# A change to a kernel

A Trainium2 kernel in raw Bass. Each change is traced through the code before it is run; then its result is given, and at the end why.

## The inputs

From the reference program:

~~~python
D_MODEL = 1024
BATCH = 1
SEQ = 512
DEPTH = 1
MEM_LEN = 256
POOL_WINDOWS = (2, 4, 8, 16)
POOL_GROUPS = 4
POOL_GROUP_DIM = D_MODEL // 8
POOL_DIM = POOL_GROUPS * POOL_GROUP_DIM
MLA_HEADS = 8
QK_NOPE_DIM = 128
QK_ROPE_DIM = 64
V_HEAD_DIM = 128
Q_LORA_RANK = 384
KV_LORA_RANK = 256
MLA_V_DIM = MLA_HEADS * V_HEAD_DIM
ROPE_THETA = 10000.0
Q_BLOCK = 128
XATTN_HEADS = 4
XATTN_HEAD_DIM = 128
XATTN_DIM = XATTN_HEADS * XATTN_HEAD_DIM
N_BRANCHES = 3
IN_SPLIT_SIZES = (POOL_DIM, Q_LORA_RANK, KV_LORA_RANK, QK_ROPE_DIM, XATTN_DIM, N_BRANCHES * D_MODEL)
D_IN = sum(IN_SPLIT_SIZES)
N_GROUPS = 4
EXPERTS_PER_GROUP = 8
N_EXPERTS = N_GROUPS * EXPERTS_PER_GROUP
TOP_K = 2
D_EXPERT = D_MODEL // 4
MOE_BLOCK = 128
RMS_EPS = 1e-6
NEG_INF = -1e30
DEPTH_2 = 2
HEAD_DIM = 64
A_Q_HEADS = 8
A_KV_HEADS = 2
WINDOW = 128
B_HEADS = 8
WIN_ROWS = 8
WIN_COLS = 16
QCOLS = 16
KCOLS = QCOLS + WIN_COLS
C_Q_HEADS = 8
C_KV_HEADS = 2
A_Q = A_Q_HEADS * HEAD_DIM
BRANCH_WIDTH = A_Q
def setup_inputs(seed=0):
    out = dict(first_inputs(seed))
    for name, value in second_inputs(seed + 1).items():
        if name != "x":
            out[name + "_2"] = value
    return out
def setup_inputs(seed=0):
    import zlib
    import numpy as np
    out = dict(_drawn_inputs(seed))
    spreads = {}
    factors = {'gate_b': 3.481,
     'q_norm_g': 3.494,
     'mem_norm_g': 3.924,
     'b_router_group': 5.914,
     'b_router_expert': 4.364,
     'ffn1_norm_2': 4.73,
     'mix_norm_2': 8.0,
     'sink_a_2': 8.0,
     'rpb_b_2': 6.037,
     'qnorm_c_2': 8.0,
     'knorm_c_2': 8.0,
     'ffn2_norm_2': 4.974,
     'final_norm_2': 2.728}
    for name, (base, spread) in spreads.items():
        noise = np.random.default_rng([zlib.crc32(name.encode()), seed]).standard_normal(out[name].shape)
        drawn = base * np.exp(spread * noise) if base else spread * noise
        out[name] = __import__('jax').numpy.asarray(drawn.astype(out[name].dtype))
    for name, factor in factors.items():
        out[name] = (out[name] * factor).astype(out[name].dtype)
    return out
~~~

## The kernel

This version passes the check below. Parts that the changes do not touch are left out, as marked.

~~~python
import math
from contextlib import ExitStack, contextmanager
import numpy as np
import concourse.bass as bass
from concourse import mybir
F32 = mybir.dt.float32
F32R = mybir.dt.float32r
I32 = mybir.dt.int32
ALU = mybir.AluOpType
ACT = mybir.ActivationFunctionType
AX = mybir.AxisListType
P = 128
# ... lines 13 to 15 left out
META = 16
L = SEQ + META
MEM = 256
HALF = L // 2
BANK = 512
# ... lines 21 to 23 left out
GRID_W = 64
# ... lines 25 to 41 left out
ACC_T, ACC_O = 2, 3
# ... lines 43 to 65 left out
class Tally:
# ... lines 67 to 70 left out
    def now(self, name):
        value = self.n.get(name, 0)
        for register, per in self.open:
            if per.get(name, 0):
                value = register * per[name] + value
        return value
# ... lines 77 to 89 left out
    def loop(self, eng, times, first=0, **per):
        per = {(("acc", int(k[3:])) if k.startswith("acc") else k): v for k, v in per.items()}
        assert per["panel"] % 2 == 0, "a loop's body takes panels from both slots alike"
        before = dict(self.n)
# ... lines 94 to 104 left out
def flat(ap):
    return ap.rearrange("p a b -> p (a b)")
# ... lines 107 to 114 left out
PAIRED_LOOP = dict(panel=6, acc0=4, acc1=2, acc2=2, acc3=6, q=2, raw=2, tab0=2, tab1=2, p_max=20, p_scores=20,
                   p_turned=20, p_exp=20, p_copied=10, p_inverse=10, p_spread=4, parts=4)
# ... lines 117 to 119 left out
LAYER_LOOP = dict(panel=188, acc0=57, acc1=52, acc2=59, acc3=78, gate=24, h=24, hid=44, layer=1, merged=8, normed=24, q=10, raw=16, squares=5,
                  sums=3, tab0=4, tab1=4, table=2, p_max=108, p_scores=108, p_turned=108, p_exp=108, p_copied=54, p_inverse=54,
# ... lines 122 to 130 left out
class Step:
    def __init__(self, M, scores, lo, hi, turns, values, scale, mode="plain", table=None, head=None,
                 opens=False, closes=False, to=None, sink=None):
        self.M, self.scores, self.lo, self.hi, self.turns, self.values = M, scores, lo, hi, turns, values
        self.scale, self.mode, self.table, self.head = scale, mode, table, head
        self.opens, self.closes, self.to, self.sink = opens, closes, to, sink
class Pair:
    def __init__(self, M, query, keys, n, tiles, out, table=None, sink=None, opens=True, closes=True, to=None, late=False):
        self.M, self.query, self.keys, self.n, self.tiles, self.out = M, query, keys, n, tiles, out
        self.table, self.sink, self.opens, self.closes, self.to, self.late = table, sink, opens, closes, to, late
class Shape:
    def __init__(self, wide, slots, stride, tiles, scale):
        self.wide, self.slots, self.stride, self.tiles, self.scale = wide, slots, stride, tiles, scale
# ... lines 144 to 153 left out
def build(nc, mem, x, meta, positions, tables, g1, g2, tab, w8, w11, wexp, y, rows_in, rows_out):
    ctx = ExitStack()
    def sb(name, shape, dt=F32):
        return ctx.enter_context(nc.sbuf_tensor(name, shape, dt))
    def sem(name):
        return ctx.enter_context(nc.semaphore(name))
    with ctx:
        X = sb("X", [P, DC, L])
        at = nc.sbuf_base
        h_hi = sb("h_hi", [P, DC, L], F32R)
        e_h_hi = nc.alloc_sbuf_tensor_at("e_h_hi", [P, 2 * W_COLS], F32, offset=at)
        at = nc.sbuf_base
        h_lo = sb("h_lo", [P, DC, L], F32R)
        e_h_lo = nc.alloc_sbuf_tensor_at("e_h_lo", [P, 2 * W_COLS], F32, offset=at)
        at = nc.sbuf_base
        hid_hi = sb("hid_hi", [P, HID, L], F32R)
        e_hid_hi = nc.alloc_sbuf_tensor_at("e_hid_hi", [P, PARTS * W_COLS], F32, offset=at)
        at = nc.sbuf_base
        hid_lo = sb("hid_lo", [P, HID, L], F32R)
        e_hid_lo = nc.alloc_sbuf_tensor_at("e_hid_lo", [P, HID * L], F32, offset=at)
        merged = sb("merged", [P, DC, L])
        raw = sb("raw", [P, 2, WIDE * P])
        at = nc.sbuf_base
        w_hi = sb("w_hi", [P, 2, WIDE * P], F32R)
        e_w_hi = nc.alloc_sbuf_tensor_at("e_w_hi", [P, W_COLS], F32, offset=at)
        at = nc.sbuf_base
        w_lo = sb("w_lo", [P, 2, WIDE * P], F32R)
        e_w_lo = nc.alloc_sbuf_tensor_at("e_w_lo", [P, W_COLS], F32, offset=at)
        qb = sb("qb", [P, 4, L])
        kb = sb("kb", [P, 2, L])
        vb = sb("vb", [P, 2, 5, P])
        s_all = sb("s_all", [P, 4 * BANK])
        s_sb = s_all[:, 0:(AHEAD + 1) * 5 * P].rearrange("p (a c) -> p a c", c=5 * P)
        p_all = sb("p_all", [P, 2 * 2 * 3 * P])
        pT = p_all[:, 0:2 * 5 * P].rearrange("p (a b c) -> p a b c", a=2, b=5)
        t32 = sb("t32", [P, 3, L])
        cs = sb("cs", [P, 2, L])
        aux = sb("aux", [P, 2, 864])
        masks = sb("masks", [P, COLUMNS["band"][1]])
        const = sb("const", [P, RESIDENT])
        p1 = sb("p1", [P, N_G1])
        p2 = sb("p2", [P, N_G2])
        weigh = sb("weigh", [P, 2 * 2 + 2 * 2 + 3 * 2])
        sinks = sb("sinks", [P, 8 + 2 + 1])
        stat = sb("stat", [P, 2, AHEAD + 1])
        share = sb("share", [P, 2 * 4])
        q_root = sb("q_root", [P, 2 * 17])
        ps = ctx.enter_context(nc.psum_tensor("ps", [P, 2 * N_ACC, BANK], F32))
        def table(name):
            return const[:, COLUMNS[name][0]:COLUMNS[name][0] + COLUMNS[name][1]]
        ident, ones, pairs = table("ident"), table("ones"), table("pairs")
        route_at = COLUMNS["rising"][0]
        n_route = COLUMNS["before"][0] + P - route_at
        def route_table(name):
# ... lines 208 to 215 left out
        aux_flat = flat(aux[:, :, :])
# ... lines 217 to 236 left out
        q_ready = sem("q_ready")
# ... lines 238 to 241 left out
        p_scores = sem("p_scores")
        p_max = sem("p_max")
        p_exp = sem("p_exp")
        p_turned = sem("p_turned")
# ... lines 246 to 291 left out
        def acc_flat(b):
            return ps[:, 2 * b:2 * b + 2, :].rearrange("p a c -> p (a c)")
        def rows_of_head(h):
            return slice(64 * h, 64 * h + 64)
        def grouped_pairs(kind):
            windowed = kind == "a"
            pairs = []
            for j in range(4):
                for i in range(4):
# ... lines 301 to 303 left out
                    pairs.append(Pair(
                        P, lambda h, j=j, i=i: qb[rows_of_head(h), j, META + P * i:META + P * (i + 1)],
                        [(lambda h, lo=META + P * k, hi=META + min(P * (k + 2), P * j1): kb[rows_of_head(h), 0, lo:hi],
# ... lines 307 to 310 left out
                        sink=(lambda h, j=j: 4 * h + j) if windowed else None, opens=i == 0, closes=i == 3, to=j,
                        late=j == 3))
            last = 1 if windowed else 4
            n = P * last
            pairs.append(Pair(
                4 * META, lambda h: aux_flat[rows_of_head(h), META_QUERIES:META_QUERIES + P],
                [(lambda h, lo=META + P * k, hi=META + min(P * (k + 2), n): kb[rows_of_head(h), 0, lo:hi], P * k)
# ... lines 318 to 320 left out
                sink=(lambda h: 8 + h) if windowed else None, to="meta", late=True))
# ... lines 322 to 324 left out
        def blocked_pairs():
            pairs = []
            for b in range(4):
                cols = slice(BLOCK_FROM[b], BLOCK_FROM[b] + KEY_COLS)
                table = lambda h, b=b: aux[:, h, TABLE_COLS * BLOCK_TYPE[b]:TABLE_COLS * (BLOCK_TYPE[b] + 1)]
                pairs.append(Pair(
# ... lines 331 to 333 left out
                    TABLE_COLS, [2 * b, 2 * b + 1, META_TILE],
                    lambda h, bank, b=b: in_blocks(ps[rows_of_head(h), bank, :])[:, :, WIN_COLS * b:WIN_COLS * (b + 1)],
                    table=table, opens=b == 0, closes=b == 3, to="grid"))
            pairs.append(Pair(
                META, lambda h: qb[rows_of_head(h), 0, 0:P], [(lambda h: kb[rows_of_head(h), 0, 0:META], 0)], META,
# ... lines 339 to 351 stand in the diff
                return p_all[:, n * (2 * (t % 2) + h):n * (2 * (t % 2) + h + 1)]
            return (aux_flat if t % 2 else p_all)[:, n * h:n * (h + 1)]
        def top_of(t, h):
            return weigh[:, 2 * (t % 2) + h:2 * (t % 2) + h + 1]
        def total_of(t, h):
# ... lines 357 to 359 left out
        def root_of(t, h):
            return q_root[:, 2 * t + h:2 * t + h + 1]
# ... lines 362 to 368 left out
        v_blocks = flat(t32[:, 1:3, :])[:, 0:8 * P]
        def mla_steps():
            steps = []
            for half in range(2):
                for i in range(4):
                    n = P * (i + 1)
                    tok = slice(P * i, n)
                    steps.append(Step(
# ... lines 377 to 379 left out
                        192 ** -0.5, "mask", masks[:, SEQ - n:SEQ], opens=i == 0, closes=i == 3, to=half))
            return steps
        def mem_steps():
            steps = []
            for hd in range(2):
                for i in range(4):
                    steps.append(Step(
                        P, [(qb[:, hd, P * i:P * (i + 1)], kb[:, hd, 0:MEM], 0)], 0, MEM, [0, P],
                        [(P * i, 0, P, [vb[:, hd, j, :] for j in range(2)], True, True)],
                        128 ** -0.5, opens=i == 0, closes=i == 3, to=hd))
            return steps
        def stretch(tile, at, n=E_COLS):
# ... lines 392 to 404 left out
        indices = flat(cs[:, :, :]).bitcast(I32)
# ... lines 406 to 430 left out
        def _(pe):
# ... lines 432 to 482 left out
            def attention(steps):
                pe.wait_ge(q_ready, T.next("q"))
                def scores(t):
                    s, b = steps[t], take(t % 2)
                    out = acc_flat(b)
                    last_of = {col: i for i, (_, _, col) in enumerate(s.scores)}
                    seen = set()
                    for i, (lhs, rhs, col) in enumerate(s.scores):
                        ins = pe.matmul(out[0:s.M, col:col + rhs.shape[-1]], lhs, rhs,
                                        start=col not in seen, stop=last_of[col] == i)
                        seen.add(col)
                    ins.then_inc(acc_full[b], 1)
                def turn(t):
                    s = steps[t]
                    pe.wait_ge(probs_ready, T.next("probs"))
                    take(ACC_T)
                    out = acc_flat(ACC_T)
                    for m, col in enumerate(s.turns):
                        ins = pe.transpose(out[:, P * m:P * (m + 1)], s_sb[:, t % (AHEAD + 1), col:col + P], ident)
                    ins.then_inc(acc_full[ACC_T], 1)
                def sum_values(t):
                    s = steps[t]
                    pe.wait_ge(acc_free[ACC_T], turned[t] + 1)
                    if s.opens:
                        take(ACC_O)
                    out = acc_flat(ACC_O)
                    for col, row, n, tiles, starts, stops in s.values:
                        for m, v in enumerate(tiles):
                            ins = pe.matmul(out[:, col:col + n], v, pT[:, t % 2, m, row:row + n],
                                            start=starts and m == 0, stop=stops and m == len(tiles) - 1)
                    if s.closes:
                        ins.then_inc(acc_full[ACC_O], 1)
                turned = {}
                for t in range(AHEAD):
                    scores(t)
                for t in range(len(steps)):
                    if t + AHEAD < len(steps):
                        scores(t + AHEAD)
                    turn(t)
                    turned[t] = T.now(("acc", ACC_T))
                    if t:
                        sum_values(t - 1)
                sum_values(len(steps) - 1)
            def paired_attention(pairs, shape, begun=None):
                scored, turned, exped = T.now("p_max"), T.now("p_turned"), T.now("p_exp")
                copied, inverted = T.now("p_copied"), T.now("p_inverse")
                for b in (0, 1, ACC_T):
# ... lines 530 to 545 stand in the diff
                    s = pairs[t]
                    pe.wait_ge(p_exp, exped + 2 * t + h + 1)
                    if shape.wide and h:
                        pe.wait_ge(p_copied[0], copied + t + 1)
                    elif t:
                        pe.wait_ge(p_copied[1 if shape.wide else h], copied + t)
                    for m in range(len(s.tiles)):
                        ins = pe.transpose(turned_of(shape, h)[:, P * m:P * (m + 1)],
                                           slot_of(shape, t, h)[:, P * m:P * (m + 1)], ident)
                    ins.then_inc(p_turned, 1)
                def values(t):
# ... lines 557 to 562 left out
                    for m, tile in enumerate(s.tiles):
                        for h in range(2):
                            pe.matmul(s.out(h, 2 * ACC_O), vb_flat[:, P * tile + 64 * h:P * tile + 64 * h + 64],
                                      p_tiles(shape, t, h)[:, P * m:P * m + s.M], start=m == 0, stop=m == last)
                    pe.wait_ge(p_inverse, inverted + t + 1)
                    for h in range(2):
                        ins = pe.matmul(s.out(h, 2 * ACC_O + 1), inverse_of(t, h).to_broadcast([P, 64]), ident[:, 0:s.M],
                                        start=True, stop=True)
                    if s.closes:
                        ins.then_inc(acc_full[ACC_O], 1)
# ... lines 573 to 580 stand in the diff
                    if begun is not None and t == 0:
                        pe.wait_ge(q_ready, T.next("q"))
                    turn(t, 0)
                    if shape.wide and t:
                        values(t - 1)
# ... lines 586 to 591 stand in the diff
                T.next("parts", sum(s.closes for s in pairs))
                if begun is not None:
                    T.next("q")
            def merge(n, o_at, deep, written=None):
                chunks = 2 * BRANCH_CHUNKS if deep else BRANCH_CHUNKS
                acts = [pair(hid_hi, hid_lo, o_at + k, n) for k in range(chunks)]
                written = written or (acc_free[ACC_O], T.now(("acc", ACC_O)) + 1)
# ... lines 599 to 612 left out
            def out_proj(n):
                ready = (merged_ready, T.now("merged"))
# ... lines 615 to 618 left out
            def normed():
                base = T.now("h")
                T.next("h", DC)
                return (h_ready, base)
            for first, n, of in ((0, SEQ, x_squares), (DC, MEM, mem_squares)):
                b = take()
                for c in range(DC):
                    pe.wait_ge(squares, first + c + 1)
# ... lines 627 to 630 left out
            mn = [(flat(hid_hi[:, 0:4, :])[:, MEM * k:MEM * (k + 1)], flat(hid_lo[:, 0:4, :])[:, MEM * k:MEM * (k + 1)])
# ... lines 632 to 641 left out
            mem_written = (acc_free[ACC_O], T.now(("acc", ACC_O)) + 1)
# ... lines 643 to 652 left out
            pe.wait_ge(h_ready, T.now("h"))
# ... lines 654 to 669 left out
            mla_written = (acc_free[ACC_O], T.now(("acc", ACC_O)) + 1)
# ... lines 671 to 674 left out
            pe.wait_ge(h_ready, T.now("h"))
# ... lines 676 to 868 left out
            def mixer():
                ready = normed()
                tiles = token_tiles(True)
                for kind in "abc":
                    rot = table("rot64")
                    if kind == "b":
                        with T.loop(pe, 2, **PAIRED_LOOP):
                            for c in range(2):
# ... lines 877 to 887 left out
                                pe.wait_ge(q_ready, T.next("q"))
                                paired_attention(blocked_pairs(), BLOCKED_B)
                    else:
# ... lines 891 to 923 left out
                        pe.wait_ge(q_ready, T.next("q"))
                        paired_attention(grouped_pairs(kind), GROUPED_A if kind == "a" else GROUPED_C,
                                         lambda: turn_values(aux_flat, tiles, ACC_O))
                    merge(L, O4, False, (parts_ready, T.now("parts")))
# ... lines 928 to 936 left out
        def _(act):
# ... lines 938 to 951 left out
            def root(b, out, n, of):
                act.activation(out, acc(b, n), ACT.Sqrt, bias=table("eps"), scale=1.0 / of).then_inc(acc_free[b], 1)
# ... lines 954 to 964 left out
            def attention(steps):
                act_of = {}
                def exps(t):
# ... lines 968 to 971 left out
                    top, total = stat[0:s.M, 0, at:at + 1], stat[0:s.M, 1, at:at + 1]
                    out = s_sb[0:s.M, at, s.lo:s.hi + (s.sink is not None)]
                    if s.mode == "plain":
                        act.activation(out, acc_flat(b)[0:s.M, s.lo:s.hi], ACT.Exp, bias=top,
                                       scale=s.scale, accum_out=total).then_inc(acc_free[b], 1)
                    else:
                        act.activation(out, out, ACT.Exp, bias=top,
                                       accum_out=total).then_inc(exp_done, 1)
                def turned(t):
                    s = steps[t]
                    full(ACC_T)
                    n = len(s.turns)
                    out = ps[:, 2 * ACC_T:2 * ACC_T + 2, :].rearrange("p a c -> p (a c)")[:, 0:n * P]
                    out = out.rearrange("p (m q) -> p m q", q=P)[:, :, 0:s.M]
                    act.activation(pT[:, t % 2, 0:n, 0:s.M], out, ACT.Copy).then_inc(acc_free[ACC_T], 1)
                exps(0)
                for t, s in enumerate(steps):
                    if t + 1 < len(steps):
                        exps(t + 1)
                    turned(t)
                    if s.closes:
                        T.acc(ACC_O)
            def paired_attention(pairs, shape):
                base, turned = T.now("p_max"), T.now("p_turned")
                def exp(t, h):
                    s = pairs[t]
                    act.wait_ge(p_max, base + 2 * t + h + 1)
                    if shape.wide and 2 * t + h > 2:
                        act.wait_ge(p_turned, turned + 2 * t + h - 2)
                    top, total = top_of(t, h)[0:s.M], total_of(t, h)[0:s.M]
                    out = slot_of(shape, t, h)[0:s.M, 0:s.n + (s.sink is not None)]
                    if shape.wide:
                        act.activation(out, scores_of(shape, t, h)[0:s.M, 0:s.n], ACT.Exp, bias=top,
                                       scale=root_of(t, h)[0:s.M], accum_out=total).then_inc(p_exp, 1)
                    else:
                        act.activation(out, out, ACT.Exp, bias=top, scale=-1.0, accum_out=total).then_inc(p_exp, 1)
                def keep(t):
                    s = pairs[t]
                    act.wait_ge(p_turned, turned + 2 * t + 2)
                    n = len(s.tiles)
                    out = p_tiles(shape, t, 1).rearrange("p (m q) -> p m q", q=P)[:, 0:n, 0:s.M]
                    src = turned_of(shape, 1)[:, 0:n * P].rearrange("p (m q) -> p m q", q=P)[:, :, 0:s.M]
                    act.activation(out, src, ACT.Copy).then_inc(p_copied[1], 1)
                def keep_inverse(t):
                    n = BANK if pairs[t].to != "meta" else pairs[t].M
                    full(ACC_O)
                    act.activation(spread[:, 0:n], ps[:, 2 * ACC_O + 1, 0:n], ACT.Copy).then_inc(p_spread, 1)
                for h in range(2):
# ... lines 1020 to 1029 stand in the diff
                T.next("p_turned", 2 * len(pairs))
            def merge(n, deep, branch=None):
                with T.loop(act, 2, **(MERGE8 if deep else MERGE4)) as i:
                    def gate(d):
                        b, k = last_of_panel()
# ... lines 1035 to 1038 left out
                        else:
                            col = G1["gate_b"] + DC * branch + d
                            act.activation(s_sb[:, d % 2, 0:n], t32[:, d % 2, 0:n], ACT.Sigmoid,
                                           bias=p1[:, bass.ds(i * 4 + col, 1)]).then_inc(gate_ready, 1)
# ... lines 1043 to 1058 left out
            act.dma_start(cs[:, 0, 0:SEQ].bitcast(I32), positions.to_broadcast([P, SEQ])).then_inc(rest_in, 16)
            act.dma_start(masks[:, 0:SEQ], tables[:, causal:causal + SEQ]).then_inc(rest_in, 16)
            act.wait_ge(const_in, 2 * 16)
            for c in range(DC):
                if c % 4 == 0:
                    act.wait_ge(x_in[c // 4], 16)
                act.activation(x_squares[:, SEQ * c:SEQ * (c + 1)], X[:, c, META:L], ACT.Square).then_inc(squares, 1)
# ... lines 1066 to 1124 left out
            act.activation(token_root, ps[:, 2 * b, 0:4], ACT.Sqrt, bias=table("eps"), scale=1.0 / D).then_inc(acc_free[b], 1)
# ... lines 1126 to 1128 left out
            act.activation(z, z, ACT.Exp).then_inc(exp_done, 1)
            T.next("exp")
            for t in range(4):
# ... lines 1132 to 1134 left out
                act.activation(h_rows[t], acc_flat(t), ACT.Copy, scale=token_root[:, t:t + 1]).then_inc(acc_free[t], 1)
# ... lines 1136 to 1138 left out
            def keep_rows(s):
# ... lines 1140 to 1142 left out
                act.activation(y_rows[s % 2], acc_flat(2), ACT.Copy).then_inc(y_row, 1)
# ... lines 1144 to 1163 left out
            for t in range(4):
                first = picked[0][t]
                act.wait_ge(picked_in[t], 32)
                act.activation(first, first, ACT.Copy, scale=share[:, t:t + 1]).then_inc(weighed, 1)
# ... lines 1168 to 1172 left out
            def sum_root():
                b, k = full()
                act.activation(as_acc(t32[:, 1, :], L), acc(b, L), ACT.Sqrt, scale=1.0 / D).then_inc(acc_free[b], 1)
# ... lines 1176 to 1201 left out
            def mixer(layer):
                for kind in "abc":
                    if kind != "b":
                        at = COLUMNS["cos_" + kind][0]
                        act.dma_start(flat(cs[:, :, :]), tables[:, at:at + 2 * L]).then_inc(table_in, 16)
# ... lines 1207 to 1219 left out
                    else:
# ... lines 1221 to 1226 left out
                        def query_root(j):
                            b, k = full()
                            if j == 3:
                                act.activation(q_root[0:4 * META, 32:34], ps[0:4 * META, 2 * b, 8:10], ACT.Sqrt,
                                               bias=table("eps")[0:4 * META], scale=1.0 / 64)
                            act.activation(q_root[:, 8 * j:8 * j + 8], ps[:, 2 * b, 0:8], ACT.Sqrt,
                                           bias=table("eps"), scale=1.0 / 64).then_inc(acc_free[b], 1)
# ... lines 1234 to 1265 left out
            for b in range(N_ACC):
                act.wait_ge(src_ready, T.next("src"))
                for c in (2 * b, 2 * b + 1):
                    act.activation(last_squares(c), X[:, c, :], ACT.Square).then_inc(squares, 1)
# ... lines 1270 to 1283 left out
        def _(ve):
# ... lines 1285 to 1291 left out
            def settle():
                ve.drain()
            def rows(ap, n):
                return as_acc(ap, n)
            def two_parts(hi, lo, value, signal):
                ve.tensor_scalar(hi, value, 1.0, None, ALU.mult)
                settle()
                ve.tensor_tensor(lo, value, hi.bitcast(F32), ALU.subtract).then_inc(signal, 1)
# ... lines 1300 to 1316 left out
            def add_square(n, src):
                settle()
                tmp, total = t32[:, 1:2, 0:n], merged[:, 0:1, 0:n]
# ... lines 1320 to 1376 left out
            def turn_sum(v, tmp, n, outs, cos=None):
                ve.tensor_tensor(v, v, cs[:, 0, 0:n] if cos is None else cos, ALU.mult)
                settle()
                for r, out in outs:
                    ve.tensor_tensor(out, v[r], tmp[r], ALU.add)
            low, high = slice(0, 64), slice(64, 128)
            def attention(steps, kind, base=0):
                def first(t):
                    s = steps[t]
                    at = t % (AHEAD + 1)
                    b, k = full(t % 2)
                    firsts[t] = (b, k)
                    scores, out = acc_flat(b)[0:s.M], s_sb[0:s.M, at, :]
                    stat_max = stat[0:s.M, 0, at:at + 1]
                    if s.mode == "plain":
                        ve.tensor_reduce(stat_max, scores[:, s.lo:s.hi], AX.X, ALU.max)
                        settle()
                        ve.tensor_scalar(stat_max, stat_max, -s.scale, None, ALU.mult).then_inc(max_ready, 1)
                        return
                    ve.scalar_tensor_tensor(out[:, s.lo:s.hi], scores[:, s.lo:s.hi], s.scale, s.table,
                                            ALU.mult, ALU.add).then_inc(acc_free[b], 1)
                    settle()
                    ve.tensor_reduce(stat_max, out[:, s.lo:s.hi], AX.X, ALU.max, negate=True).then_inc(max_ready, 1)
                def second(t):
# ... lines 1401 to 1405 left out
                    else:
                        ve.wait_ge(exp_done, T.next("exp"))
                    total = stat[0:s.M, 1, at:at + 1]
                    ve.reciprocal(total, total)
                    settle()
                    out = s_sb[0:s.M, at, s.lo:s.hi]
                    ve.tensor_scalar(out, out, total, None, ALU.mult).then_inc(probs_ready, 1)
                    skip(ACC_T)
                def finish(s):
                    b, k = full(ACC_O)
                    o = acc_flat(b)
                    where = {"mla": base * 2 + s.to, "mem": base * 2 + (MEM_O + s.to)}[kind]
                    at = (slice(None), bass.ds(where, 1), slice(0, SEQ))
                    src = o[:, 0:BANK].rearrange("p (c q) -> p c q", c=1)
                    two_parts(hid_hi[at], hid_lo[at], src, acc_free[ACC_O])
                firsts = {}
                for t in range(AHEAD):
                    first(t)
                for t in range(len(steps)):
                    second(t)
                    if t + AHEAD < len(steps):
                        first(t + AHEAD)
                    if t and steps[t - 1].closes:
                        finish(steps[t - 1])
                finish(steps[-1])
            def paired_attention(pairs, shape, where, begun=None, later=None):
                scored, turned, exped, kept = T.now("p_scores"), T.now("p_turned"), T.now("p_exp"), T.now("p_spread")
                def first(t, h):
                    s = pairs[t]
                    ve.wait_ge(p_scores, scored + 2 * t + h + 1)
                    scores, top = scores_of(shape, t, h)[0:s.M, 0:s.n], top_of(t, h)[0:s.M]
                    if shape.wide:
                        ve.tensor_reduce(top, scores, AX.X, ALU.max, negate=True)
                        settle()
                        ve.tensor_tensor(top, top, root_of(t, h)[0:s.M], ALU.mult).then_inc(p_max, 1)
                        return
                    if t > 1:
                        ve.wait_ge(p_turned, turned + 2 * t + h - 3)
                    out, least = slot_of(shape, t, h)[0:s.M], 3.0e38
                    if s.sink is not None:
                        least = sinks[0:s.M, s.sink(h):s.sink(h) + 1]
                        ve.tensor_copy(out[:, s.n:s.n + 1], least)
                    else:
                        ve.memset(out[:, s.n:s.n + 1], 0.0)
                    ve.tensor_tensor_reduce(out[:, 0:s.n], scores, s.table(h), -shape.scale, least, ALU.add, ALU.min,
                                            top).then_inc(p_max, 1)
                def invert(t):
                    s = pairs[t]
                    ve.wait_ge(p_exp, exped + 2 * t + 2)
                    at, to = 4 + 2 * (t % 2), 8 + 2 * (t % 3)
                    ve.reciprocal(weigh[0:s.M, to:to + 2], weigh[0:s.M, at:at + 2]).then_inc(p_inverse, 1)
                def keep(t):
                    s = pairs[t]
                    ve.wait_ge(p_turned, turned + 2 * t + 1)
                    n = len(s.tiles)
                    out = p_tiles(shape, t, 0).rearrange("p (m q) -> p m q", q=P)[:, 0:n, 0:s.M]
                    src = turned_of(shape, 0)[:, 0:n * P].rearrange("p (m q) -> p m q", q=P)[:, :, 0:s.M]
                    ve.tensor_copy(out, src).then_inc(p_copied[0], 1)
                def weigh_out(t):
                    n = BANK if pairs[t].to != "meta" else pairs[t].M
# ... lines 1466 to 1472 left out
                    at, src = where(pairs[t].to)
                    two_parts(hid_hi[at], hid_lo[at], src, parts_ready)
                closed = []
                for h in range(2):
                    first(0, h)
# ... lines 1478 to 1490 stand in the diff
                        weigh_out(t - 1)
                last = len(pairs) - 1
                if pairs[last - 1].closes:
                    finish(last - 1)
# ... lines 1495 to 1498 left out
                for name in ("p_scores", "p_turned", "p_exp"):
                    T.next(name, 2 * len(pairs))
                T.next("p_spread", len(closed))
            def merge(n, deep, first, into):
                with T.loop(ve, 2, **(MERGE8 if deep else MERGE4)) as i:
                    def gate(d):
                        b, k = full()
                        if first:
# ... lines 1507 to 1510 left out
                        return b, k, T.now("gate")
                    def up(d, g):
# ... lines 1513 to 1521 left out
                        ve.tensor_tensor(merged[at], merged[at], tmp, ALU.add).then_inc(gate_used, 1)
# ... lines 1523 to 1533 left out
            def add_to_x(n, d, factor=1.0, cols=slice(0, L), b=None):
                b, k = full(b)
                x_d = X[:, bass.ds(d, 1), cols]
# ... lines 1537 to 1540 left out
                if factor == 1.0:
                    ve.tensor_tensor(x_d, x_d, src, ALU.add).then_inc(acc_free[b], 1)
                else:
                    ve.scalar_tensor_tensor(x_d, src, factor, x_d, ALU.mult, ALU.add).then_inc(acc_free[b], 1)
            def x_seq(c):
                return X[:, c, META:L]
            def x_all(c):
                return X[:, c, :]
            def route():
                per, width = 4, N_GROUPS + PER_GROUP
                def wide4(ap, n):
                    return ap.unsqueeze(2).to_broadcast([P, per, n])
                def same(ap, n):
                    return ap.unsqueeze(1).to_broadcast([P, per, n])
# ... lines 1555 to 1607 left out
                ve.wait_ge(exp_done, T.next("exp"))
# ... lines 1609 to 1621 left out
                for slot, one in enumerate((one_1, one_2)):
                    for j in range(N_GROUPS):
                        at = picks[:, per * EXPERTS * slot:per * EXPERTS * (slot + 1)]\
                            .rearrange("p (t n) -> p t n", t=per)[:, :, PER_GROUP * j:PER_GROUP * (j + 1)]
                        ve.tensor_tensor(at, one, one_g[:, :, j:j + 1].to_broadcast([P, per, PER_GROUP]), ALU.mult)
                settle()
                ve.tensor_tensor(t32[:, 2, 0:per * EXPERTS], picks[:, 0:per * EXPERTS], picks[:, per * EXPERTS:], ALU.add)\
                  .then_inc(counts_ready, 1)
                tt(s_12, p_1, p_2, ALU.add)
# ... lines 1631 to 1643 left out
                for more in range(2, SEQ // CAP):
                    ve.scalar_tensor_tensor(over, cnt, float(more * CAP), over, ALU.is_gt, ALU.add)
                    settle()
                ve.tensor_tensor_scan(upto, ones[:, 0:EXPERTS], over, 0.0, ALU.mult, ALU.add)
                settle()
                tt(delta, upto, over, ALU.subtract)
                ve.tensor_scalar(delta, delta, float(CAP), float((EXPERTS - 1) * CAP), ALU.mult, ALU.add)
                settle()
                tt(delta, delta, route_table("rows_of"), ALU.subtract)
                def every(ap):
                    return ap.unsqueeze(1).to_broadcast([P, per, EXPERTS])
# ... lines 1655 to 1657 left out
                tt(at, at, every(route_table("rows_of")), ALU.add)
                ve.tensor_tensor(D, ranks, D, ALU.add).then_inc(acc_free[b], 1)
                settle()
                two = both.rearrange("p (s n) -> p s n", s=2)
                tt(two, picks.rearrange("p (s n) -> p s n", s=2), D.unsqueeze(1).to_broadcast([P, 2, per * EXPERTS]), ALU.mult)
                reduce(rows, both.rearrange("p (s e) -> p s e", e=EXPERTS), ALU.add)
                def in_steps(ap, n):
                    return ap.unsqueeze(2).to_broadcast([P, 2 * per, n])
                def same_all(ap, n):
                    return ap.unsqueeze(1).to_broadcast([P, 2 * per, n])
                ids = route_table("ids")
                tt(past, in_steps(rows, STEPS + 1), same_all(route_table("steps"), STEPS + 1), ALU.is_ge)
                reduce(step_of, past[:, :, 1:STEPS], ALU.add)
                ve.scalar_tensor_tensor(column_of, step_of, -float(P), rows, ALU.mult, ALU.add)
# ... lines 1672 to 1677 left out
                tt(at_most, upto.unsqueeze(1).to_broadcast([P, OVERFLOW, EXPERTS]),
                   route_table("rising").unsqueeze(2).to_broadcast([P, OVERFLOW, EXPERTS]), ALU.is_le)
                reduce(owner, at_most, ALU.add)
                ve.tensor_scalar(owner, owner, float(PARTS * P), None, ALU.mult)
                b, k = full()
                ve.tensor_scalar(index, ps[:, 2 * b, 0:2 * STEPS], NONE, None, ALU.add).then_inc(acc_free[b], 1)
                settle()
                ve.tensor_copy(row_index, index).then_inc(rows_ready, 1)
                tt(w_rows, owner.unsqueeze(2).to_broadcast([P, OVERFLOW, PARTS]),
                   route_table("w_row").unsqueeze(1).to_broadcast([P, OVERFLOW, PARTS]), ALU.add)
# ... lines 1688 to 1702 left out
                        lo_part(c, uses[c])
                return write
            for s in acc_free:
                ve.sem_inc(s, 1)
            ve.sem_inc(gate_used, 2)
            ve.memset(s_all[:, :], 0.0)
            ve.memset(weigh[:, :], 1.0)
            ve.memset(q_root[:, :], 1.0)
            ve.memset(aux[:, 1, SEQ:], 0.0)
            ve.memset(merged[:, :, :], 0.0)
            ve.wait_ge(const_in, 2 * 16)
            def parts_of(n, src, gain, hi, lo, in_):
                def lo_part(c):
                    ve.wait_ge(normed_hi, uses[c])
                    ve.tensor_tensor(lo(c), t32[:, 2 * (c % 2), 0:n], hi(c).bitcast(F32), ALU.subtract).then_inc(h_ready, 1)
                uses = []
# ... lines 1719 to 1748 left out
            ve.tensor_scalar(turns, ang, 1.0 / two_pi, big, ALU.mult, ALU.add)
# ... lines 1750 to 1752 left out
            for part in (c1, c2, c3):
                ve.scalar_tensor_tensor(ang, turns, -part, ang, ALU.mult, ALU.add)
# ... lines 1755 to 1758 left out
            ve.scalar_tensor_tensor(r, turns, math.pi / 2, ang, ALU.add, ALU.add)
# ... lines 1760 to 1763 left out
            with T.loop(ve, 2, **MEM_LOOP) as g:
# ... lines 1765 to 1773 left out
                ve.drain().then_inc(q_ready, 1)
# ... lines 1775 to 1793 left out
            ve.tensor_tensor(qb[:, 3, 0:SEQ], qb[:, 3, 0:SEQ], t32[:, 2, 0:SEQ], ALU.add).then_inc(sums_ready, 1)
# ... lines 1795 to 1802 left out
            with T.loop(ve, MLA_PAIRS, **MLA_LOOP) as g:
# ... lines 1804 to 1810 left out
                ve.drain().then_inc(q_ready, 1)
# ... lines 1812 to 1867 left out
            def take_x(s, to):
                ve.wait_ge(x_turned, s + 1)
                ve.tensor_copy(x_cols[to], acc_flat(0)).then_inc(x_ready, 1)
# ... lines 1871 to 1901 left out
            for t in range(4):
                first, second = picked[0][t], picked[1][t]
                ve.wait_ge(weighed, t + 1)
                ve.scalar_tensor_tensor(first, second, share[:, 4 + t:5 + t], first, ALU.mult, ALU.add).then_inc(summed, 1)
# ... lines 1906 to 1910 left out
            def next_chunk(d, gain):
                settle()
                ve.tensor_scalar(t32[:, 2 * (d % 2), :], X[:, d, :], p_of(gain, d), None, ALU.mult).then_inc(normed_chunk, 1)
# ... lines 1914 to 1921 left out
            def ffn(gain, finish=False):
                for g in range(GROUPS):
                    T.turn = 0
                    def unit(j, c, first=False):
# ... lines 1926 to 1931 left out
                        ve.wait_ge(silu_ready, T.now("hid"))
# ... lines 1933 to 1967 left out
            def mixer():
# ... lines 1969 to 1973 left out
                for kind in "abc":
                    if kind == "b":
                        with T.loop(ve, 2, **PAIRED_LOOP) as g:
                            for c in range(2):
# ... lines 1978 to 1993 left out
                                ve.tensor_copy(vb_flat[:, 0:8 * P], acc_flat(b)).then_inc(acc_free[b], 1)
# ... lines 1995 to 1997 left out
                                ve.drain().then_inc(q_ready, 1)
                                for half in range(2):
                                    ve.wait_ge(tab_in[half], T.next("tab%d" % half) * 16)
                                def chunk(to, c=c, g=g):
                                    cols, n = (slice(0, META), META) if to == "meta" else (slice(META, L), BANK)
# ... lines 2003 to 2018 left out
                    if kind == "a":
# ... lines 2020 to 2030 left out
                        ve.drain().then_inc(q_ready, 1)
                        scaled_raw(v_raw)
                    else:
# ... lines 2034 to 2042 left out
                        rotate(0)
                        key_norm(*sums)
                        for c in range(1, 4):
                            scaled_raw(t32[:, (c + 1) % 3, :])
                            sums = skip()
                            rotate(c)
                        ve.wait_ge(acc_free[sums[0]], sums[1] + 1)
                        ve.reciprocal(q_root[:, 0:24], q_root[:, 0:24])
                        ve.drain().then_inc(q_ready, 1)
                        scaled_raw(v_raw)
                        sums = skip()
                    turned_part(t32[:, 2, :], L, ACC_O)
                    def chunks(to):
                        if to == "meta":
                            return ((slice(None), slice(O4, O4 + 4), slice(0, META)),
                                    weighted[:, 0, 0:4 * META].rearrange("p (a c) -> p a c", c=META))
                        return (slice(None), slice(O4 + to, O4 + to + 1), slice(META, L)), weighted[:, :, 0:BANK]
                    def values():
                        copy_values(ACC_O)
                        ve.drain().then_inc(q_ready, 1)
                    def last_queries():
                        turn_sum(t32[:, 1, :], t32[:, 2, :], L, [(slice(0, P), qb[:, 3, :])])
                        if kind == "c":
                            ve.wait_ge(acc_free[sums[0]], sums[1] + 1)
                            ve.reciprocal(q_root[:, 24:34], q_root[:, 24:34])
                        settle()
                        ve.tensor_copy(qm.rearrange("p (a c) -> p a c", c=META), qb[:, 0:4, 0:META]).then_inc(q_ready, 1)
                    paired_attention(grouped_pairs(kind), GROUPED_A if kind == "a" else GROUPED_C, chunks, values,
                                     last_queries)
                    continue_with(kind)
                settle()
                ve.memset(merged[:, 0, :], EPS * D / P)
                for d in range(DC):
# ... lines 2076 to 2080 left out
            def scaled_chunk(c):
                h = t32[:, 2 * (c % 2), :]
                ve.tensor_scalar(h[:, 0:META], X[:, c, 0:META], first_gain[:, c:c + 1], None, ALU.mult)
                ve.tensor_scalar(h[:, META:L], X[:, c, META:L], joint_gain[:, c:c + 1], None, ALU.mult).then_inc(normed_chunk, 1)
                gained[c] = T.next("normed")
            for b in range(N_ACC):
# ... lines 2087 to 2090 left out
                x_two = X[:, 2 * b:2 * b + 2, META:L]
                ve.tensor_tensor(x_two, x_two, ps[:, 2 * b:2 * b + 2, :], ALU.add).then_inc(acc_free[b], 1)
# ... lines 2093 to 2095 left out
            for c in range(DC):
# ... lines 2097 to 2100 left out
                if c == DC - 4:
# ... lines 2102 to 2104 left out
                    ve.tensor_scalar(merged[upper, 0, META:L], ps[upper, 2 * b, :], 1.0 / rows_n, EPS * EPS * D / rows_n,
                                     ALU.mult, ALU.add)
                    ve.tensor_scalar(merged[upper, 0, 0:META], ps[upper, 2 * b + 1, 0:META], 1.0 / rows_n, EPS * D / rows_n,
                                     ALU.mult, ALU.add).then_inc(acc_free[b], 1)
# ... lines 2109 to 2115 left out
            def scale_final(c):
                x_c = X[:, bass.ds(c, 1), META:L]
# ... lines 2118 to 2200 left out
        def _(sp):
            T = Tally()
            for half in range(2):
                chunks = slice(DC // 2 * half, DC // 2 * (half + 1))
                sp.dma_start(X[:, chunks, META:L], x[:, chunks, :]).then_inc(x_in[half], 16)
            sp.dma_start(mem_raw[:, 0:DC * MEM], mem).then_inc(mem_in, 16)
            sp.dma_start(X[:, :, 0:META], meta).then_inc(rest_in, 16)
# ... lines 2208 to 2265 left out
    at = 0
# ... lines 2267 to 2272 left out
def constant_tables():
    t = np.zeros((P, N_COLUMNS), np.float32)
    def put(name, a):
        at, n = COLUMNS[name]
# ... lines 2277 to 2302 left out
    after = np.where(p[None, :] <= p[:, None], 0, NEG)
    put("causal", np.concatenate([np.zeros((P, SEQ - P)), after], axis=1))
    before = np.where(p[None, :] >= p[:, None], 0, NEG)
    nought, none = np.zeros((P, P)), np.zeros((P, META))
# ... lines 2307 to 2313 left out
    col = np.where(tok >= META, (tok - META) % GRID_W, tok).astype(np.float32)
# ... lines 2315 to 2383 left out
        at = {"a": 0, "b": 768, "c": 2304}
# ... lines 2385 to 2407 left out
        both = np.concatenate([a["w_gate_e"][0][e], a["w_up_e"][0][e]], axis=1)
# ... lines 2409 to 2412 left out
def laid_out(a):
# ... lines 2414 to 2420 left out
    for b in (0, 1, 3):
        row, col, key_row, key_col = (v.reshape([-1 if i == at else 1 for at in range(4)]) for i, v in enumerate((
# ... lines 2423 to 2426 left out
        at = np.where(seen, (2 * WIN_COLS - 1) * (key_row - row + 7) + off, 15 * (2 * WIN_COLS - 1))
        at = np.broadcast_to(at, (8, WIN_COLS, 8, KEY_COLS)).reshape(P, BLOCK_KEYS)
# ... lines 2429 to 2464 left out
~~~

## The check

Each version is built for the chip and then run in the instruction-level simulator with its race detector on. The run must end, and the outputs must be finite and agree with the reference within bounds. A version can fail by a data race, a semaphore race, a deadlock, NaN or inf, wrong values, a read of memory that it has not written, or a refusal by the build. The simulator fills memory that was never written with NaN and refuses most reads of bytes that still belong to an earlier tile. The race detector takes semaphore waits and drains, with what follows from them, as order. Queue order serves between TensorE's matmuls and transposes, except in the row-tile case below; on another engine it does not order a compute instruction's write after an earlier compute instruction's read, whatever the distance. It also counts as data races, when nothing orders them, two engines on one PSUM bank and 32-partition quadrant, reads included; two matmuls from different row tiles of one tiling mode into one bank and quadrant; and two Pool instructions in which different Q7 cores both read or both write the same 16 partitions, the cores being counted from each operand's start partition. A wait on an engine's compute instruction covers its earlier compute instructions. Most reads of SBUF or PSUM bytes last written under another tensor's name are refused, padding included.

## Change 1, to the kernel above

~~~diff
--- before.py
+++ after.py
@@ -339,13 +339,25 @@
                 [META_TILE], lambda h, bank: ps[rows_of_head(h), bank, 0:META],
                 table=lambda h: aux[0:META, h, BLOCK_KEYS:TABLE_COLS], to="meta"))
             return pairs
+        ps_flat = flat(ps[:, :, :])
+        def score_at(t, h):
+            return 14 * P * h + L * (t % 2)
         def scores_of(shape, t, h):
-            return acc_flat(h) if shape.wide else ps[:, 2 * (t % 2) + h, :]
+            if shape.wide:
+                at = score_at(t, h)
+                return ps_flat[:, at:at + L]
+            return ps[:, 2 * (t % 2) + h, :]
+        def score_parts(shape, t, h, col, n):
+            if not shape.wide:
+                return [(0, n)]
+            at = score_at(t, h) + col
+            cut = min(n, BANK - at % BANK)
+            return [(0, cut), (cut, n)] if cut < n else [(0, n)]
         def slot_of(shape, t, h):
             at = shape.stride * ((2 * t + h) % shape.slots)
             return s_all[:, at:at + shape.stride]
         def turned_of(shape, h):
-            return acc_flat(ACC_T) if shape.wide else ps[:, 2 * ACC_T + h, :]
+            return ps_flat[:, 9 * P:14 * P] if shape.wide else ps[:, 2 * ACC_T + h, :]
         def p_tiles(shape, t, h):
             n = P * shape.tiles
             if shape.tiles == 3:
@@ -530,16 +542,17 @@
                     pe.wait_ge(acc_free[b], T.now(("acc", b)) + 1)
                 def scores(t):
                     s = pairs[t]
-                    if shape.wide and t:
-                        pe.wait_ge(p_exp, exped + 2 * t)
+                    if shape.wide and t > 1:
+                        pe.wait_ge(p_exp, exped + 2 * (t - 1))
                     elif t > 1:
                         pe.wait_ge(p_max, scored + 2 * (t - 1))
                     for k, (keys, col) in enumerate(s.keys):
                         for h in range(2):
                             rhs = keys(h)
                             n = rhs.shape[-1] if len(rhs.shape) == 2 else rhs.shape[-1] * rhs.shape[-2]
-                            ins = pe.matmul(scores_of(shape, t, h)[:, col:col + n], s.query(h), rhs,
-                                            start=True, stop=True)
+                            for lo, hi in score_parts(shape, t, h, col, n):
+                                ins = pe.matmul(scores_of(shape, t, h)[:, col + lo:col + hi], s.query(h),
+                                                rhs[:, lo:hi] if shape.wide else rhs, start=True, stop=True)
                             if k == len(s.keys) - 1:
                                 ins.then_inc(p_scores, 1)
                 def turn(t, h):
@@ -573,8 +586,10 @@
                 scores(0)
                 if begun is not None:
                     begun()
+                if shape.wide:
+                    scores(1)
                 for t in range(len(pairs)):
-                    if t + 1 < len(pairs):
+                    if not shape.wide and t + 1 < len(pairs):
                         if begun is not None and pairs[t + 1].late:
                             pe.wait_ge(q_ready, T.now("q") + 1)
                         scores(t + 1)
@@ -586,6 +601,10 @@
                     turn(t, 1)
                     if not shape.wide and t:
                         values(t - 1)
+                    if shape.wide and t + 2 < len(pairs):
+                        if pairs[t + 2].late:
+                            pe.wait_ge(q_ready, T.now("q") + 1)
+                        scores(t + 2)
                 values(len(pairs) - 1)
                 for name, per in (("p_max", 2), ("p_turned", 2), ("p_exp", 2), ("p_copied", 1), ("p_inverse", 1)):
                     T.next(name, per * len(pairs))
@@ -1020,10 +1039,15 @@
                     exp(0, h)
                 for t in range(len(pairs)):
                     if t + 1 < len(pairs):
-                        for h in range(2):
-                            exp(t + 1, h)
+                        exp(t + 1, 0)
+                        if not shape.wide:
+                            exp(t + 1, 1)
+                    if shape.wide and t and pairs[t - 1].closes:
+                        keep_inverse(t - 1)
                     keep(t)
-                    if t and pairs[t - 1].closes:
+                    if shape.wide and t + 1 < len(pairs):
+                        exp(t + 1, 1)
+                    if not shape.wide and t and pairs[t - 1].closes:
                         keep_inverse(t - 1)
                 keep_inverse(len(pairs) - 1)
                 T.next("p_max", 2 * len(pairs))
@@ -1478,13 +1502,20 @@
                 if begun is not None:
                     begun()
                 for t in range(len(pairs)):
-                    if t + 1 < len(pairs):
+                    if shape.wide:
+                        if t + 1 < len(pairs):
+                            first(t + 1, 0)
+                        keep(t)
+                        if t + 1 < len(pairs):
+                            first(t + 1, 1)
+                    elif t + 1 < len(pairs):
                         for h in range(2):
                             first(t + 1, h)
                     if later is not None and t == 1:
                         later()
                     invert(t)
-                    keep(t)
+                    if not shape.wide:
+                        keep(t)
                     if t > 1 and pairs[t - 2].closes:
                         finish(t - 2)
                     if t and pairs[t - 1].closes:
~~~

### Trace

1. The diff, hunk by hunk.
- Hunk 1: `ps_flat` flattens `ps` ([P, 2*N_ACC, 512] fp32). Wide scores move from `acc_flat(h)` to `ps_flat[:, at:at+L]`, with `at = 14*P*h + L*(t%2)`. `score_parts` cuts a matmul at a bank edge. Wide `turned_of` moves from `acc_flat(ACC_T)` to `ps_flat[:, 9*P:14*P]`.
- Hunk 2: TensorE `scores(t)` waits, when wide, on `p_exp >= exped + 2*(t-1)` for t > 1, and issues one matmul per part.
- Hunk 3: wide shapes issue `scores(1)` directly after `begun()`; the look-ahead at the top of the loop stays for narrow shapes only.
- Hunk 4: wide shapes issue `scores(t+2)` at the end of trip t, with the `late` wait on `q_ready`.
- Hunk 5: ScalarE wide order becomes `exp(t+1,0)`, `keep_inverse(t-1)`, `keep(t)`, `exp(t+1,1)`.
- Hunk 6: VectorE wide order becomes `first(t+1,0)`, `keep(t)`, `first(t+1,1)`, `later`, `invert(t)`.

2. Which shape is wide. The `Shape` constants are left out. The wide branch reads `root_of`, that is `q_root`, and VectorE inverts `q_root[:, 0:24]` in the `else` of `kind == "a"` and `q_root[:, 24:34]` under `kind == "c"`. So the wide path belongs to kind c: 16 pairs and one meta pair, 17, matching `q_root` of `2 * 17` columns.

3. Bank map. L = 512 + 16 = 528, P = 128, BANK = 512. `ACC_O = 3` uses banks 6 and 7, so `ps` spans 8 banks, 4096 columns.
- h=0, even t: columns 0..528, bank 0 and the first 16 columns of bank 1.
- h=0, odd t: 528..1056, bank 1 from column 16, and bank 2 up to flat column 1056.
- turned: 1152..1792, bank 2 (1152..1536) and bank 3 (1536..1792).
- h=1, even t: 1792..2320, bank 3 (1792..2048) and bank 4 (2048..2320).
- h=1, odd t: 2320..2848, bank 4 (2320..2560) and bank 5.
The byte ranges are disjoint and end below 3072, where `ACC_O` starts. The banks are shared: bank 1 by both parities of h=0, bank 4 by both parities of h=1, banks 2 and 3 by scores and transposes. Before the change each region had its own two banks: 0-1, 2-3, 4-5.

4. Are the matmul outputs legal? For kind c `last = 4`, so the meta pair has keys of `min(P*(k+2), n)` spans, 256 columns each, at `col = P*k`. For h=1, even t: at 1792, `at % BANK` = 256, cut = 256, one part in bank 3; col 256 gives 2048, bank 4. For h=0, odd t: 528 % 512 = 16, one part; col 256 gives 784 % 512 = 272, cut = 240, parts (0,240) and (240,256). For h=1, odd t: 2320 % 512 = 272, cut 240, two parts; col 256 gives 2576, one part in bank 5. Every part stays in one bank. The transposes write 128 columns at 1152, 1280, 1408, 1536, 1664; the edge at 1536 falls between two of them. Each matmul has `start=True, stop=True`, so cleared written-bits lose no partial sum. The operands are legal.

5. Does the `p_scores` count hold? `then_inc` follows the inner part loop and lands on the last `ins` for the last key group, once per head: 2 per pair, as `T.next(name, 2 * len(pairs))` expects. The key list of the token pairs is partly left out; its column count `s.n` is not printed for them. `turned_of` holding 5 tiles and the region width L indicate 512 keys plus 16 meta keys.

6. First trip, TensorE against VectorE. TensorE issues `scores(0)`, then `begun()`, then the new `scores(1)`. In `scores(1)` both `shape.wide and t > 1` and `elif t > 1` are false, so there is no wait. The old code held `scores(1)` on `p_exp >= exped + 2`, the end of both exps of pair 0; that wait is gone for t = 1. `begun` is `turn_values(aux_flat, tiles, ACC_O)`, whose body is left out. VectorE runs `first(0,0)` and `first(0,1)` on entry, each waiting only on `p_scores`, and `tensor_reduce(top, scores, ...)` reads `[0:s.M, 0:s.n]` with M = 128, all four quadrants. ScalarE's `exp(0,h)` then reads the same scores after `p_max`.

7. What collides in step 6? `scores(1)` with h=1, col 0 writes 2320..2560, bank 4. `first(0,1)` reads 1792..1792+n, which reaches bank 4 once n > 256. `scores(1)` with h=0 writes bank 1 from 528, and `first(0,0)` reaches bank 1 once n > 512. Does any printed line order them? Between `scores(0)` and `scores(1)` no wait on `p_max` or `p_exp` is printed, and the readers wait on `p_scores >= scored + 1` or `+ 2`, which `scores(0)` alone meets. The Trainium skill, "PSUM — Partial Sum Buffer", states that two engines on one bank and quadrant collide even at disjoint columns. Only the unseen `turn_values` could hold this first instance back, so the steady state is traced next.

8. Trip t = 0 and the middle. At the end of trip 0 TensorE issues `scores(2)`, waiting `p_exp >= exped + 2`: exps (0,0) and (0,1). Its earlier waits in the trip are `q_ready`, `p_exp >= exped + 1` and `+ 2`, and `p_copied[0] >= copied + 1`, the VectorE `keep(0)`. In the new VectorE order `keep(0)` comes after `first(1,0)` and before `first(1,1)`. So `first(1,1)`, reading 2320 onward (bank 4), is not covered. `scores(2)` with h=1, col 256 writes 2048..2304, bank 4. ScalarE's `exp(1,1)` reads the same bank 4 and raises `p_exp` to `exped + 4`, above the awaited value. Nothing orders them. The same holds at t = 8: `scores(10)` against `first(9,1)` and `exp(9,1)`. At the last trips `scores(16)` meets `first(15,1)`; with `n = P * last` = 512 printed for that pair, its second key group writes bank 4, though its `late` wait on `q_ready` was met at VectorE's trip 1 and covers nothing of pair 15.

9. The transposes. `turn(0,0)` waits `p_exp >= exped + 1` and writes 1152..1792, banks 2 and 3. `exp(0,1)` reads 1792..2048, bank 3, and signals `exped + 2`. Tiles 3 and 4 of the transpose write bank 3 with no order against that read. Also VectorE's `keep(0)` reads bank 3 after `p_turned >= turned + 1`, with no wait on `exp(0,1)`. These are further conflicts in the first trip.

10. Row tiles. `s.query(h)` takes `rows_of_head(h)`, partitions 0-63 or 64-127, so the two heads are different row tiles. h=0 writes banks 0, 1, 2 and h=1 banks 3, 4, 5: the score matmuls of different heads share no bank. This one closes.

11. Deadlock? TensorE trip t needs `p_exp` up to 2t+2 and `p_copied[0] >= t+1`. VectorE `keep(t)` follows `first(t+1,0)`, which needs `scores(t+1)`, issued in trip t-1. ScalarE `exp(t+1,0)` needs `p_turned >= 2t`, from trip t-1, and `keep(t)` needs `turn(t,1)`, which needs VectorE `keep(t)`. The `late` wait for pair 12 falls at the end of trip 10, and `later()` runs in VectorE's trip 1 after `first(2,1)`, whose scores come in trip 0. `keep_inverse(t-1)` needs `values(t-1)`, issued after `turn(t,0)`, which needs only earlier ScalarE work. The printed waits form no cycle.

12. Narrow shapes. `score_parts` returns `[(0, n)]`, `rhs` is unsliced, and all three orders reduce to the old ones.

13. Weighing. Build legality closes in step 4, counts in step 5, progress in step 11. The bank sharing of step 3 leaves TensorE writes unordered against VectorE and ScalarE reads on one bank and quadrant in steps 7, 8 and 9. These are missing orders on every schedule, met in the first wide attention, and the check counts them as data races. The forecast is a PSUM bank conflict reported by the race detector.

Verdict before the run: it fails with a data race (chance of passing: 3 in 100).

### Result

The version failed with a data race.

~~~text
PsumBankConflict: PSUM bank conflict (core 0): DVE READ(ps) and the earlier PE WRITE(ps) both use PSUM bank 1, partitions 0-31, and nothing orders them: the earlier instruction is PE instruction #9495 and engine DVE is only synchronized with PE instructions through #9485.
Prior Instruction I-8112 :  PE Matmult out=[dt.float32@ps_set+784:[[4096, 128], [1, 240]]] in=[dt.float32@kb_set+272:[[1056, 64], [1, 240]], dt.float32@qb_set+144:[[2112, 64], [1, 128]]] start_tensor_calc=True stop_tensor_calc=True tile_size=(64, 128) tile_position=(0, 0) 
Current Instruction I-17146 : DVE TensorReduce wait:S[p_scores]>=75 out=[dt.float32@weigh_set:[[14, 128], [1, 1]]] in=[dt.float32@ps_set:[[4096, 128], [1, 528]]] op=AluOpType.max axis=AxisListType.X negate=True 
~~~

## Why change 1 failed

Another version passed the same check. Against the failing version (the hunks that bear on the fault; 5 others are left out):

~~~diff
--- before.py
+++ after.py
@@ -339,25 +340,13 @@
                 [META_TILE], lambda h, bank: ps[rows_of_head(h), bank, 0:META],
                 table=lambda h: aux[0:META, h, BLOCK_KEYS:TABLE_COLS], to="meta"))
             return pairs
-        ps_flat = flat(ps[:, :, :])
-        def score_at(t, h):
-            return 14 * P * h + L * (t % 2)
         def scores_of(shape, t, h):
-            if shape.wide:
-                at = score_at(t, h)
-                return ps_flat[:, at:at + L]
-            return ps[:, 2 * (t % 2) + h, :]
-        def score_parts(shape, t, h, col, n):
-            if not shape.wide:
-                return [(0, n)]
-            at = score_at(t, h) + col
-            cut = min(n, BANK - at % BANK)
-            return [(0, cut), (cut, n)] if cut < n else [(0, n)]
+            return acc_flat(h) if shape.wide else ps[:, 2 * (t % 2) + h, :]
         def slot_of(shape, t, h):
             at = shape.stride * ((2 * t + h) % shape.slots)
             return s_all[:, at:at + shape.stride]
         def turned_of(shape, h):
-            return ps_flat[:, 9 * P:14 * P] if shape.wide else ps[:, 2 * ACC_T + h, :]
+            return acc_flat(ACC_T) if shape.wide else ps[:, 2 * ACC_T + h, :]
         def p_tiles(shape, t, h):
             n = P * shape.tiles
             if shape.tiles == 3:
@@ -542,17 +531,16 @@
                     pe.wait_ge(acc_free[b], T.now(("acc", b)) + 1)
                 def scores(t):
                     s = pairs[t]
-                    if shape.wide and t > 1:
-                        pe.wait_ge(p_exp, exped + 2 * (t - 1))
+                    if shape.wide and t:
+                        pe.wait_ge(p_max, scored + 2 * t)
                     elif t > 1:
                         pe.wait_ge(p_max, scored + 2 * (t - 1))
                     for k, (keys, col) in enumerate(s.keys):
                         for h in range(2):
                             rhs = keys(h)
                             n = rhs.shape[-1] if len(rhs.shape) == 2 else rhs.shape[-1] * rhs.shape[-2]
-                            for lo, hi in score_parts(shape, t, h, col, n):
-                                ins = pe.matmul(scores_of(shape, t, h)[:, col + lo:col + hi], s.query(h),
-                                                rhs[:, lo:hi] if shape.wide else rhs, start=True, stop=True)
+                            ins = pe.matmul(scores_of(shape, t, h)[:, col:col + n], s.query(h), rhs,
+                                            start=True, stop=True)
                             if k == len(s.keys) - 1:
                                 ins.then_inc(p_scores, 1)
                 def turn(t, h):
@@ -586,10 +574,8 @@
                 scores(0)
                 if begun is not None:
                     begun()
-                if shape.wide:
-                    scores(1)
                 for t in range(len(pairs)):
-                    if not shape.wide and t + 1 < len(pairs):
+                    if t + 1 < len(pairs):
                         if begun is not None and pairs[t + 1].late:
                             pe.wait_ge(q_ready, T.now("q") + 1)
                         scores(t + 1)
@@ -601,10 +587,6 @@
                     turn(t, 1)
                     if not shape.wide and t:
                         values(t - 1)
-                    if shape.wide and t + 2 < len(pairs):
-                        if pairs[t + 2].late:
-                            pe.wait_ge(q_ready, T.now("q") + 1)
-                        scores(t + 2)
                 values(len(pairs) - 1)
                 for name, per in (("p_max", 2), ("p_turned", 2), ("p_exp", 2), ("p_copied", 1), ("p_inverse", 1)):
                     T.next(name, per * len(pairs))
@@ -1015,15 +997,9 @@
                 def exp(t, h):
                     s = pairs[t]
                     act.wait_ge(p_max, base + 2 * t + h + 1)
-                    if shape.wide and 2 * t + h > 2:
-                        act.wait_ge(p_turned, turned + 2 * t + h - 2)
                     top, total = top_of(t, h)[0:s.M], total_of(t, h)[0:s.M]
                     out = slot_of(shape, t, h)[0:s.M, 0:s.n + (s.sink is not None)]
-                    if shape.wide:
-                        act.activation(out, scores_of(shape, t, h)[0:s.M, 0:s.n], ACT.Exp, bias=top,
-                                       scale=root_of(t, h)[0:s.M], accum_out=total).then_inc(p_exp, 1)
-                    else:
-                        act.activation(out, out, ACT.Exp, bias=top, scale=-1.0, accum_out=total).then_inc(p_exp, 1)
+                    act.activation(out, out, ACT.Exp, bias=top, scale=-1.0, accum_out=total).then_inc(p_exp, 1)
                 def keep(t):
                     s = pairs[t]
                     act.wait_ge(p_turned, turned + 2 * t + 2)
@@ -1459,9 +1430,11 @@
                     ve.wait_ge(p_scores, scored + 2 * t + h + 1)
                     scores, top = scores_of(shape, t, h)[0:s.M, 0:s.n], top_of(t, h)[0:s.M]
                     if shape.wide:
-                        ve.tensor_reduce(top, scores, AX.X, ALU.max, negate=True)
-                        settle()
-                        ve.tensor_tensor(top, top, root_of(t, h)[0:s.M], ALU.mult).then_inc(p_max, 1)
+                        if 2 * t + h > 2:
+                            ve.wait_ge(p_turned, turned + 2 * t + h - 2)
+                        ve.tensor_tensor_reduce(slot_of(shape, t, h)[0:s.M, 0:s.n], scores,
+                                                nought[0:s.M].to_broadcast([s.M, s.n]), root_of(t, h)[0:s.M], 3.0e38,
+                                                ALU.add, ALU.min, top).then_inc(p_max, 1)
                         return
                     if t > 1:
                         ve.wait_ge(p_turned, turned + 2 * t + h - 3)
~~~

`score_at` puts head 0's scores at 0..528 for even t and 528..1056 for odd t, so both use bank 1 (columns 512..1024). I-17146 reads 528 columns from offset 0 after `p_scores`, which is `first(0, 0)` of kind c (75 = 34 from kind a + 40 from kind b + 1); its last 16 lie in bank 1. I-8112 writes 240 columns at 784 = 528 + 256, the first part cut by `score_parts`, in the new `scores(1)` (its query at `qb` offset 144 = META + P is pair 1's), where `t > 1` skips every wait. VectorE waits only for `scores(0)`.

The check counts two engines on one bank and quadrant as a race. The Trainium skill, "PSUM — Partial Sum Buffer", states that disjoint columns still collide, raising error 1004 with wrong reads, so a chip would be harmed when the two overlap (not run).

Before the change, each head owned two banks through `acc_flat(h)`, and `pe.wait_ge(p_exp, exped + 2 * t)` held `scores(t)` behind both exps of pair t-1.

The passing version cures it. It restores `acc_flat(h)` and `acc_flat(ACC_T)`, removes the early `scores(1)` and `scores(t + 2)`, and waits `p_max >= scored + 2 * t`. That wait suffices because `tensor_tensor_reduce` now copies the scores to `slot_of` and signals `p_max`, and `exp` reads SBUF. The bank 4 and bank 3 conflicts vanish too, since no two regions share a bank and that wait holds each head's next scores behind VectorE's reads of its last ones.

The trace in hindsight. Step 7 decided it: `scores(1)` writes bank 1 from 528 with no wait while `first(0,0)` reaches bank 1 once n > 512. The message matches bank, engines and step 4's part (784, 240 columns). 

Step 2 inferred the wide shape from `q_root`; step 5 inferred `s.n`, which the 528-column read settles. Steps 6 and 7 left `turn_values` open: the message shows VectorE synchronized only through #9485, short of the write at #9495, so the read is not ordered after it; the write also ran first, so `turn_values` did not hold it behind the read. The bank 4 and bank 3 conflicts of steps 8 and 9 and the progress argument of step 11 were not run; the passing version lacks those shared banks.

To carry over. When a change repacks PSUM regions at offsets that are not multiples of 512 fp32 columns, map each region to its banks. Then check that every TensorE write is ordered against every reader of the same bank and quadrant, not only of the same columns.
